# A change to a kernel

A Trainium2 kernel in Tile. Each change is traced through the code before it is run; then its result is given, and at the end why.

## The inputs

From the reference program:

~~~python
D_MODEL = 1024
BATCH = 1
SEQ = 256
DEPTH = 1
GRID_W = 64
CTX_LEN = 256
ATTN_WIDTH = 512
N_HEADS = 8
N_KV_HEADS = 2
HEAD_DIM = ATTN_WIDTH // N_HEADS
KV_REP = N_HEADS // N_KV_HEADS
KV_WIDTH = N_KV_HEADS * HEAD_DIM
CONV_WIDTH = D_MODEL - ATTN_WIDTH
CONV_HEADS = 8
CONV_K = 3
MIX_WIDTH = ATTN_WIDTH + CONV_WIDTH
IN_COLS = ATTN_WIDTH + 2 * KV_WIDTH + 3 * CONV_WIDTH
ROPE_THETA = 10000.0
ROPE_AXIS_DIM = HEAD_DIM // 2
ROPE_FREQS = ROPE_AXIS_DIM // 2
Q_BLOCK = 128
N_GROUPS = 4
EXPERTS_PER_GROUP = 8
N_EXPERTS = N_GROUPS * EXPERTS_PER_GROUP
TOP_K = 2
D_EXPERT = 768
MOE_BLOCK = 128
N_MOD = 6
EPS = 1e-6
CHUNK = 64
D_FF = 2816
FFN_RES_WEIGHT = 0.5
ADA_SUBLAYERS = 3
ADA_WIDTH = ADA_SUBLAYERS * 3 * D_MODEL
MLA_HEADS = 8
MLA_Q_RANK = 256
MLA_KV_RANK = 128
MLA_NOPE = 64
MLA_ROPE = 32
MLA_V = 64
CA_HEADS = 8
CA_HEAD_DIM = 64
CA_LEFT_CHUNKS = 8
CA_BAND = CA_LEFT_CHUNKS + 1
MAX_REL_DIST = 256
CA_WIDTH = CA_HEADS * CA_HEAD_DIM
NEG_INF = -1e30
def setup_inputs(seed=0):
    out = dict(first_inputs(seed))
    for name, value in second_inputs(seed + 1).items():
        if name != "x":
            out[name + "_2"] = value
    return out
def setup_inputs(seed=0):
    import zlib
    import numpy as np
    out = dict(_drawn_inputs(seed))
    spreads = {}
    factors = {'norm1_g': 4.949,
     'q_norm_g': 8.0,
     'k_norm_g': 8.0,
     'attn_out_g': 6.32,
     'conv_out_g': 8.0,
     'norm2_g': 4.715,
     'final_g': 2.836,
     'mla_q_norm_2': 8.0,
     'mla_kv_norm_2': 2.829,
     'rel_bias_2': 4.384,
     'ffn2_norm_2': 3.848}
    for name, (base, spread) in spreads.items():
        noise = np.random.default_rng([zlib.crc32(name.encode()), seed]).standard_normal(out[name].shape)
        drawn = base * np.exp(spread * noise) if base else spread * noise
        out[name] = __import__('jax').numpy.asarray(drawn.astype(out[name].dtype))
    for name, factor in factors.items():
        out[name] = (out[name] * factor).astype(out[name].dtype)
    return out
~~~

## The kernel

This version passes the check below. Parts that the changes do not touch are left out, as marked.

~~~python
import math
from contextlib import ExitStack
import numpy as np
import concourse.bass as bass
import concourse.tile as tile
from concourse import mybir
from concourse.bass import ds
from concourse._compat import with_exitstack
F32 = mybir.dt.float32
F32R = mybir.dt.float32r
I32 = mybir.dt.int32
AF = mybir.ActivationFunctionType
OP = mybir.AluOpType
AX = mybir.AxisListType
PSUM = bass.MemoryType.PSUM
DRAM = bass.MemoryType.DRAM
P = 128
D = 1024
KD = D // P
T = 256
EPS = 1e-6
NEG = -1e30
THETA = 10000.0
SCRATCH = 1024
_COLS = {}
def _const_table():
    parts = []
    def add(name, a):
        a = np.asarray(a, np.float32)
        _COLS[name] = (sum(p.shape[1] for p in parts), a.shape[1])
        parts.append(a)
# ... lines 32 to 50 left out
    return np.concatenate(parts, axis=1).astype(np.float32), n_keep
CONST, N_KEEP = _const_table()
_VEC = {}
def _layout(inputs):
    parts = []
    def add(name, *vs):
        a = np.concatenate([np.reshape(v, (-1, P)) for v in vs], axis=0).T
        _VEC[name] = (sum(p.shape[1] for p in parts), a.shape[1])
        parts.append(a)
    I = inputs
# ... lines 61 to 79 left out
    wgr = np.concatenate([I["w_group"][0], I["w_router"][0]], axis=1)
    wgr = np.reshape(wgr, (KD, P, 36)).transpose(1, 0, 2)
# ... lines 82 to 89 left out
def tile_kernel(ctx: ExitStack, tc: tile.TileContext, A: dict, out: bass.AP, dbg=None):
    nc = tc.nc
    SB = dict(reuse_waits="tile")
    def dump(name, t):
        if dbg and name in dbg:
            nc.sync.dma_start(dbg[name], t)
    psum = {}
    def cut(**tags):
        if psum:
            psum["stack"].close()
        psum.clear()
        psum["stack"] = ExitStack()
        ctx.push(psum["stack"].__exit__)
        psum["pool"] = psum["stack"].enter_context(
            tc.tile_pool(name="psum_" + "_".join(tags), bufs=1, space=PSUM, **SB))
        psum["tags"] = tags
    def bank(tag, name):
        return psum["pool"].tile([P, 512], F32, tag=tag, bufs=psum["tags"][tag], name=name)
    def acc_bank(name="acc"):
        return bank("acc", name)
    def mm_bank(name="mm"):
        return bank("mm", name)
    def tp_bank(name="tp"):
        return bank("tp", name)
    cut(mm=6, tp=2)
    def split(hi, lo, src, eng=None):
        nc.scalar.copy(hi, src)
        (eng or nc.vector).tensor_tensor(lo, src, hi.bitcast(F32), op=OP.subtract)
    def mm3(o, sh, sl, mh, ml, start, stop):
        nc.tensor.matmul(o, sh, mh, start=start, stop=False)
        nc.tensor.matmul(o, sh, ml, start=False, stop=False)
        nc.tensor.matmul(o, sl, mh, start=False, stop=stop)
    keep = ctx.enter_context(tc.tile_pool(name="keep", bufs=1))
    small = ctx.enter_context(tc.tile_pool(name="small", bufs=2))
    K = keep.tile([P, N_KEEP], F32, name="K")
    nc.scalar.dma_start(K, A["konst"][:, 0:N_KEEP])
    def kc(name):
        o, n = _COLS[name]
        return K[:, o:o + n]
    ident = kc("ident")
    NV = sum(n for _, n in _VEC.values())
    VEC = keep.tile([P, NV], F32, name="VEC")
    nc.sync.dma_start(VEC, A["vec"])
    def gcol(name):
        o, n = _VEC[name]
        return VEC[:, o:o + n]
    eps = keep.tile([P, 1], F32, name="eps")
    nc.vector.memset(eps, EPS)
    ones = keep.tile([P, P], F32, name="ones")
    nc.gpsimd.memset(ones, 1.0)
    S24 = keep.tile([P, 24], F32, name="S24")
    nc.scalar.activation(S24, VEC[:, 0:24], AF.Silu)
    sc1_, sc2_ = S24[:, 0:8], S24[:, 16:24]
    X = keep.tile([P, 2, D], F32, name="X")
    mods = keep.tile([P, 6, KD], F32, name="mods")
    wides = {}
    def open_wide():
        wides["stack"] = ExitStack()
        ctx.push(wides["stack"].__exit__)
        wides["pool"] = wides["stack"].enter_context(tc.tile_pool(name="wide", bufs=1, **SB))
    def wide(shape, tag, name=None):
        return wides["pool"].tile(shape, F32, tag=tag, bufs=dict(tmp=2, dg=4, full=2, sq=4)[tag], name=name or tag)
    def load_part(pool, W, part):
        raws = []
        for q in range(2):
            raw = pool.tile([P, 4, D], F32, tag="raw", name="raw")
            nc.sync.dma_start(raw, W[q * 512:(q + 1) * 512, part * D:(part + 1) * D]
                              .rearrange("(k p) n -> p k n", p=P))
            raws.append(raw)
        return raws
    def gemv(*args):
        for R in gemv_steps(*args):
            pass
        return R
    def gemv_steps(raws, sT, bias=None, R=None):
        ps = mm_bank("gv")
        if R is None:
            R = wide([P, 512], "tmp", "R")
# ... lines 168 to 180 left out
    def all_sums(acc):
        ps = mm_bank("gv")
        R = wide([P, 512], "tmp", "R")
        for j in range(4):
            nc.tensor.matmul(ps[32 * j:32 * j + 32, :256], ones[:, 0:32], acc[:, 256 * j:256 * j + 256],
                             start=True, stop=True, tile_position=(0, 32 * j))
        nc.scalar.copy(R[:, 0:256], ps[:, :256])
        return R
    def gemv_cols(R):
        tp = tp_bank()
        for half in range(2):
            nc.tensor.transpose(tp[:, half * P:(half + 1) * P], R[:, half * P:(half + 1) * P], ident)
        return tp[:, 0:256].rearrange("p (h m) -> p h m", h=2)
    def jh(c):
        return c.rearrange("p (j h) -> p h j", h=2)
    def gemv_mod(R, dst, b, g=None, col=0):
        nc.vector.tensor_tensor(jh(dst), gemv_cols(R)[:, :, col:col + 97:32], jh(b), op=OP.add)
        if g is not None:
            nc.vector.scalar_tensor_tensor(dst, dst, 1.0, g, op0=OP.add, op1=OP.mult)
    def gemv_modp(R, dst, b, g=None):
        R, m = R[:, 0:256], R[:, 256:512]
        qk = lambda a: a.rearrange("p (q k) -> p q k", k=KD)
        nc.vector.tensor_tensor(qk(m), qk(R), ka("dsel")[:, :, None].to_broadcast([P, 32, KD]), op=OP.mult)
        nc.vector.tensor_reduce(dst, m.rearrange("p (q k) -> p k q", k=KD), axis=AX.X, op=OP.add)
        nc.vector.tensor_tensor(dst, dst, b, op=OP.add)
        if g is not None:
            nc.vector.scalar_tensor_tensor(dst, dst, 1.0, g, op0=OP.add, op1=OP.mult)
    def row_sums(*args):
        for k in row_sums_steps(*args):
            pass
    def row_sums_steps(raws, s, acc, brow=None):
        nc.scalar.activation(acc, raws[0][:, 0], AF.Copy, scale=s[:, 0:1])
        if brow is not None:
            r, row = brow
            nc.vector.tensor_tensor(acc[r:r + 1], acc[r:r + 1], row, op=OP.add)
        for k in range(1, KD):
            nc.vector.scalar_tensor_tensor(acc, raws[k // 4][:, k % 4], s[:, k:k + 1], acc, op0=OP.mult, op1=OP.add)
            yield k
    def sum_cols(acc, dst, b, g=None):
        gemv_mod(all_sums(acc), dst, b, g)
    def sum_bcast(acc):
        for n in sum_bcast_steps(acc):
            pass
    def sum_bcast_steps(acc):
        for n in range(2):
            ns = slice(512 * n, 512 * n + 512)
            ps = mm_bank("bc")
            nc.tensor.matmul(ps, ones, acc[:, ns], start=True, stop=True)
            nc.scalar.copy(acc[:, ns], ps)
            yield n
    def keep_warm(n, src, bank=acc_bank):
        ps = bank("warm")
        for i in range(n):
            nc.tensor.matmul(ps[:, 0:src.shape[-1]], ident, src, start=True, stop=True)
    dry = small.tile([P, 1], F32, name="dry", bufs=1)
    junk = small.tile([P, 512], mybir.dt.bfloat16, name="junk", bufs=1)
    def sumsq(dst, src):
        nc.scalar.activation(junk[:, 0:src.shape[-1]], src, AF.Square, accum_out=dst)
    def diag(r):
        dg = wide([P, P], "dg")
        nc.vector.tensor_scalar(dg, ident, r, None, op0=OP.mult)
        return dg
    def row_rstd(x, r=None):
        s2 = small.tile([P, 2], F32, tag="s2", bufs=4, name="s2")
        if r is None:
            r = small.tile([P, 1], F32, tag="rs", bufs=4, name="rs")
        sumsq(s2[:, 0:1], x[:, 0:512])
        nc.vector.tensor_scalar(s2[:, 0:1], s2[:, 0:1], 1.0 / D, EPS, op0=OP.mult, op1=OP.add)
        sumsq(s2[:, 1:2], x[:, 512:1024])
        nc.scalar.activation(r, s2[:, 1:2], AF.Sqrt, bias=s2[:, 0:1], scale=1.0 / D)
        nc.vector.reciprocal(r, r)
        return r
    def scale_split(hi, lo, src, sc, sh, pool_lo=False):
        full = wide([P, T], "full")
        nc.scalar.activation(hi, src, AF.Identity, bias=sh, scale=sc)
        nc.vector.tensor_scalar(full, src, sc, sh, op0=OP.mult, op1=OP.add)
        (nc.gpsimd if pool_lo else nc.vector).tensor_tensor(lo, full, hi.bitcast(F32), op=OP.subtract)
    def norm_banks(*tags):
        return [bank(tag, "xT") for tag in tags]
    def norm_T(banks, x, t, n, s2=None):
        if s2 is not None:
            sumsq(s2[:, t, n:n + 1], x[:, t, 512 * n:512 * n + 512])
        for k in range(4 * n, 4 * n + 4):
            o = (k % 2) * T + t * P
            nc.tensor.transpose(banks[k // 2][:, o:o + P], x[:, t, k * P:(k + 1) * P], ident)
    def rstd(r, s2, t):
        nc.vector.tensor_scalar(s2[:, t, 0:1], s2[:, t, 0:1], 1.0 / D, EPS, op0=OP.mult, op1=OP.add)
        nc.scalar.activation(r, s2[:, t, 1:2], AF.Sqrt, bias=s2[:, t, 0:1], scale=1.0 / D)
    def norm_rows(rb, r, t):
        nc.vector.reciprocal(r, r)
        nc.tensor.matmul(rb[:, t * P:(t + 1) * P], ones, diag(r), start=True, stop=True)
    def norm_out(banks, rb, scol, bcol, hi, lo):
        rbs = wide([P, T], "sq", "rbs")
        nc.scalar.copy(rbs, rb[:, 0:T])
        fulls = []
        for k in range(KD + 1):
# ... lines 277 to 287 left out
    g_keep = ctx.enter_context(tc.tile_pool(name="g_keep", bufs=1, **SB))
    GT2 = g_keep.tile([P, D], F32, name="GT2")
    GS2 = g_keep.tile([P, D], F32, name="GS2")
    SH2 = g_keep.tile([P, D], F32, name="SH2")
    G1 = g_keep.tile([P, D], F32, name="G1")
    R5 = GT2[:, 768:1024]
    gs2p = g_keep.tile([P, KD], F32, name="gs2p")
    sh2p = g_keep.tile([P, KD], F32, name="sh2p")
    rs = g_keep.tile([P, 2], F32, name="rs")
    open_wide()
    st_ak = ExitStack()
    ak = st_ak.enter_context(tc.tile_pool(name="ak", bufs=1, **SB))
    wgr = ak.tile([P, KD, 36], F32, name="wgr")
    Lc = ak.tile([P, 36], F32, name="Lc")
    def ka(name):
        o, n = _COLS[name]
        return KA[:, o - N_KEEP:o - N_KEEP + n]
    GT1 = G1
    hc = [ak.tile([P, KD, T], F32R, name=n) for n in ("hch", "hcl")]
    mhi, mlo = hc
    qs_ = ak.tile([P, 8, T], F32R, name="qs_")
    C = ak.tile([P, 2, D], F32, name="C")
    KA = ak.tile([P, CONST.shape[1] - N_KEEP], F32, name="KA")
    oT = C[:, 0].rearrange("p (i t) -> p i t", i=4)
    cv = C[:, 1].rearrange("p (i t) -> p i t", i=4)
# ... lines 313 to 316 left out
    rq = ak.tile([P, 2, 4, 2], F32, name="rq")
    st_ring = ExitStack()
    ring = st_ring.enter_context(tc.tile_pool(name="ringA", bufs=5, side="right", **SB))
    st_a1 = ExitStack()
    a1 = st_a1.enter_context(tc.tile_pool(name="a1", bufs=1, **SB))
    nc.sync.dma_start(C, A["ctx"][0].rearrange("(t p) d -> p t d", p=P))
    nc.sync.dma_start(X, A["x"][0].rearrange("(t p) d -> p t d", p=P))
    nc.scalar.dma_start(KA, A["konst"][:, N_KEEP:])
    nc.scalar.dma_start(wgr, A["wgr"])
    Wm, Bm = A["w_mod"][0], A["b_mod"]
    Wa, Ba = A["w_ada_2"][0], A["b_ada_2"]
    BR = ak.tile([P, D], F32, name="BR")
    def brow(j):
        return 32 * j, BR[32 * j:32 * j + 1]
    parts = {i: load_part(ring, Wm, i) for i in range(2)}
    nc.scalar.dma_start(BR[0:97:32, :], Bm[0, 2 * D:6 * D].rearrange("(j n) -> j n", j=4))
    sT1, sT2 = (ak.tile([P, KD, 32], F32, name=f"sT{i}") for i in (1, 2))
    nc.vector.tensor_copy(sT2, sc2_[:, :, None].to_broadcast([P, KD, 32]))
    for i in range(2):
        nc.vector.tensor_copy(sT1[:, :, 16 * i:16 * i + 16], S24[:, 8 * i:8 * i + 8, None].to_broadcast([P, 8, 16]))
    big = a1.tile([P, 16, T], F32, name="big")
    xT = big.rearrange("p (k s) t -> p k s t", s=2)
    for s_, src in ((0, C), (1, X)):
        dg = [diag(row_rstd(src[:, t])) for t in range(2)]
        for k in range(0, KD, 2):
            ps = mm_bank("xT")
            for kk in range(2):
                for t in range(2):
                    nc.tensor.matmul(ps[:, kk * T + t * P:kk * T + (t + 1) * P],
                                     src[:, t, (k + kk) * P:(k + kk + 1) * P], dg[t], start=True, stop=True)
            nc.scalar.copy(xT[:, k:k + 2, s_], ps.rearrange("p (k t) -> p k t", k=2))
    cols = a1.tile([P, 2, 2, KD], F32, name="cols")
    for part in range(2):
        R = gemv(parts.pop(part), sT1)
        v = gemv_cols(R)
        keep_warm((28, 14)[part], R[:, 0:P], mm_bank)
        for i in range(2):
            dst = cols[:, part, i]
            nc.vector.tensor_tensor(jh(dst), v[:, :, 16 * i:16 * i + 97:32], jh(gcol(f"b_mod{part}")), op=OP.add)
            if part:
                nc.vector.scalar_tensor_tensor(dst, dst, 1.0, gcol("norm1_g"), op0=OP.add, op1=OP.mult)
    nc.vector.tensor_copy(sT1[:, :, 16:32], sT1[:, :, 0:16])
    Win = A["w_in"][0]
    gates = [big[:, 4 * i:4 * i + 4] for i in range(3)]
    kv_raw = big[:, 12:16].rearrange("p (a b) t -> p a b t", a=2)
    def load_cols(c0, n, W=Win, pool=None):
        raw = (pool or ring).tile([P, KD, n], F32, tag="raw", name="raw")
        nc.sync.dma_start(raw, W[:, c0:c0 + n].rearrange("(k p) n -> p k n", p=P))
        return raw
    def proj_tile(pool, src, h, o, eng=None):
        wh = pool.tile([P, KD, P], F32R, tag="wh", bufs=2, name="wh")
        wl = pool.tile([P, KD, P], F32R, tag="wl", bufs=2, name="wl")
        if len(src.shape) == 4:
            v = lambda w: w.rearrange("p k (two d) -> p k two d", two=2)
        else:
            v = lambda w: w
        split(v(wh), v(wl), src, eng)
        for hh, oo in zip(h, o):
            for k in range(KD):
                mm3(oo, wh[:, k], wl[:, k], hh[0][:, k], hh[1][:, k], k == 0, k == KD - 1)
    def head_stats(tiles, pool):
        ps = mm_bank("hs")
        for i, sq in enumerate(tiles):
            nc.tensor.matmul(ps[32 * i:32 * i + 32, :T], ka("ind"), sq, start=True, stop=True,
                             tile_position=(0, 32 * i))
        return ps
    def head_rinv(ps, n):
        nc.scalar.activation(rinv[0:32 * n], ps[0:32 * n, :T], AF.Sqrt, bias=eps[0:32 * n])
        nc.vector.reciprocal(rinv[0:32 * n], rinv[0:32 * n])
    def head_bcast(i, n):
        ps = mm_bank("hb")
        nc.tensor.matmul(ps[:, :T], ka(f"bsel{i}")[0:32 * n], rinv[0:32 * n], start=True, stop=True)
        return ps[:, :T]
    def square(src, eng=None):
        sq = wide([P, T], "sq")
        if eng is None:
            nc.scalar.activation(sq, src, AF.Square)
        else:
            eng.tensor_tensor(sq, src, src, op=OP.mult)
        return sq
    def rope(dst, src, cos, sin, pool):
        ps = mm_bank("sw")
        nc.tensor.matmul(ps[:, :T], kc("perm"), src, start=True, stop=True)
        t1 = pool.tile([P, T], F32, tag="rp1", bufs=2, name="rp1")
        t2 = pool.tile([P, T], F32, tag="rp2", bufs=2, name="rp2")
        nc.gpsimd.tensor_tensor(t1, src, cos, op=OP.mult)
        nc.vector.tensor_tensor(t2, ps[:, :T], sin, op=OP.mult)
        nc.gpsimd.tensor_tensor(dst, t1, t2, op=OP.add)
    rawkv = load_cols(512, 256)
    raw_q = load_cols(0, 512)
    hx = [a1.tile([P, KD, T], F32R, name=n) for n in ("hxh", "hxl")]
    for i, h in ((1, hc), (0, hx)):
        for k in range(KD):
            scale_split(h[0][:, k], h[1][:, k], xT[:, k, 1 - i], cols[:, 1, i, k:k + 1], cols[:, 0, i, k:k + 1],
                        k % 3 == 2)
    parts[2] = load_part(ring, Wm, 2)
    for s_ in range(2):
        ps = mm_bank("kv")
        proj_tile(a1, rawkv[:, :, s_ * P:(s_ + 1) * P], [hc, hx], [ps[:, 0:T], ps[:, T:2 * T]], nc.gpsimd)
        nc.scalar.copy(kv_raw[:, s_], ps.rearrange("p (a t) -> p a t", a=2))
    raw_g = {1: load_cols(1280, 512)}
    qg = ak.tile([P, 1], F32, name="qg")
    nc.vector.tensor_scalar(qg, gcol("q_norm_g"), 0.125, None, op0=OP.mult)
    sqs = []
    def q_tile(i):
        ps = mm_bank("q")
        proj_tile(a1, raw_q.rearrange("p k (two i d) -> p k i two d", two=2, i=4)[:, :, i], [hx], [ps[:, 0:T]])
        sqs.append(square(ps[:, :T]))
        qn = a1.tile([P, T], F32, tag="qn", bufs=2, name="qn")
        nc.scalar.activation(qn, ps[:, :T], AF.Copy, scale=qg)
        return qn
    def q_stack(i, src):
        for half in range(2):
            nat, oth = slice(64 * half, 64 * half + 64), slice(64 - 64 * half, 128 - 64 * half)
            nc.scalar.copy(qs_[nat, 4 * half + i], src[nat])
            nc.vector.tensor_tensor(qs_[oth, 4 * half + i], src[nat], qs_[nat, 4 * half + i].bitcast(F32),
                                    op=OP.subtract)
    def q_rope(i):
        rope(qns[i], qns[i], ka("cos1"), ka("sin1"), a1)
        q_stack(i, qns[i])
    def k_stack(c, src):
        cs = slice(c * T, (c + 1) * T)
        for half in range(2):
            nat, oth = slice(64 * half, 64 * half + 64), slice(64 - 64 * half, 128 - 64 * half)
            nc.scalar.copy(khh[nat, half, cs], src[nat])
            nc.scalar.copy(khh[oth, half, cs], src[nat])
            nc.vector.tensor_tensor(klz[nat, half, cs], src[nat], khh[nat, half, cs].bitcast(F32), op=OP.subtract)
    for half in range(2):
        oth = slice(64 - 64 * half, 128 - 64 * half)
        nc.vector.tensor_scalar(klz[oth, half], ones[oth, 0:1].to_broadcast([64, 512]), 0.0, None, op0=OP.mult)
    qns = [q_tile(0)]
    ps = head_stats([square(kv_raw[:, 0, a], nc.gpsimd) for a in range(2)], a1)
    head_rinv(ps, 2)
    qns.append(q_tile(1))
    q_rope(0)
    kg = gcol("k_norm_g")
    kn0 = a1.tile([P, T], F32, tag="kn", bufs=1, name="kn0")
    nc.vector.scalar_tensor_tensor(kn0, kv_raw[:, 0, 0], kg, head_bcast(0, 2), op0=OP.mult, op1=OP.mult)
    k_stack(0, kn0)
    kn = a1.tile([P, T], F32, tag="kn", bufs=1, name="kn")
    nc.vector.scalar_tensor_tensor(kn, kv_raw[:, 0, 1], kg, head_bcast(1, 2), op0=OP.mult, op1=OP.mult)
    qns.append(q_tile(2))
    q_rope(1)
    rope(kn, kn, ka("cos1"), ka("sin1"), a1)
    k_stack(1, kn)
    qns.append(q_tile(3))
    row_sums(parts.pop(2), sc1_, GT1, brow(0))
    q_rope(2)
    tp = tp_bank()
    for src in range(2):
        for t in range(2):
            a = 2 * src + t
            nc.tensor.transpose(tp[:, a * P:(a + 1) * P], kv_raw[:, 1, src, t * P:(t + 1) * P], ident)
    nc.vector.tensor_copy(vtok, tp.rearrange("p (a d) -> p a d", a=4))
    raw_g[2] = load_cols(1792, 512)
    parts[3] = load_part(ring, Wm, 3)
    cw = gcol("conv_w")
    for g in (1, 2, 0):
        raw = raw_g.pop(g)
        for i in range(4):
            if g == 1 and i == 1:
# ... lines 478 to 490 left out
            else:
                nc.scalar.copy(gates[g][:, i], ps[:, :T])
        if g == 1:
            raw_g[0] = load_cols(768, 512)
            R3 = gemv(parts.pop(3), sT1)
            sh2c = ak.tile([P, KD], F32, name="sh2c")
            gemv_mod(R3, sh2c, gcol("b_mod3"))
            gemv_modp(R3, sh2p, gcol("b_mod3p"))
            ps = head_stats(sqs, a1)
            qs = a1.tile([P, T], F32, tag="kn", bufs=1, name="qs")
            nc.vector.tensor_copy(qs, ps[:, :T])
            tp = tp_bank()
            for t in range(2):
                nc.tensor.transpose(tp[:, t * P:(t + 1) * P], qs[:, t * P:(t + 1) * P], ident)
            for t in range(2):
                nc.scalar.activation(rq[:, t], tp[:, t * P:(t + 1) * P].rearrange("p (i m) -> p i m", i=4)[:, :, 0:2],
                                     AF.Sqrt, bias=eps)
            nc.vector.reciprocal(rq, rq)
        elif g == 2:
            parts[4] = load_part(ring, Wm, 4)
    st_a1.close()
    st_ao = ExitStack()
    ao = st_ao.enter_context(tc.tile_pool(name="ao", bufs=1, **SB))
    st_ao2 = ExitStack()
    ao2 = st_ao2.enter_context(tc.tile_pool(name="ao2", bufs=1, **SB))
    wo_raw = [[pool.tile([P, 4, 512], F32, name=f"wo_raw{n}{q}") for q in (1, 0)][::-1] for n, pool in ((0, ao2), (1, ao))]
    Wo = A["w_out"][0]
    def load_wo(q, n):
        ns = slice(n * 512, (n + 1) * 512)
        w = wo_raw[n][q]
        if q:
            nc.sync.dma_start(w, Wo[512:1024, ns].rearrange("(k p) n -> p k n", p=P))
        else:
            for half in range(2):
                nc.sync.dma_start(w[64 * half:64 * half + 64],
                                  Wo[256 * half:256 * half + 256, ns].rearrange("(i p) n -> p i n", p=64))
    load_wo(1, 0)
    parts[5] = load_part(ring, Wm, 5)
    row_sums(parts.pop(4), sc1_, GS2)
    load_wo(1, 1)
    load_wo(0, 0)
    load_wo(0, 1)
    parts[6] = load_part(ring, Wa, 0)
    sh_f1 = mods[:, 0]
    sc_f1 = mods[:, 1]
    sh_mx = mods[:, 2]
    parts[7] = load_part(ring, Wa, 1)
    def merge_heads(*args):
        for i in merge_steps(*args):
            pass
    def merge_steps(src, base, g, sqs):
        head_rinv(head_stats(sqs, ao), 4)
        for i in range(4):
            m = wide([P, T], "full")
            nc.vector.scalar_tensor_tensor(m, src[:, i], gcol(g)[:, i:i + 1], head_bcast(i, 4),
                                           op0=OP.mult, op1=OP.mult)
            split(mhi[:, base + i], mlo[:, base + i], m)
            yield i
    cut(S=3, o=1, tp=2, mm=2)
    st_at = ExitStack()
    at = st_at.enter_context(tc.tile_pool(name="at", bufs=1, **SB))
    sqs, pes, PTs = [], [], []
    def scores(i, t, half):
        S = bank("S", "S")
        q = qs_[:, 4 * half + i, t * P:(t + 1) * P]
        nc.tensor.matmul(S, q, khh[:, half], start=True, stop=False)
        nc.tensor.matmul(S, q, klz[:, half], start=False, stop=True)
        r = rq[:, t, i, half:half + 1]
        nm = small.tile([P, 2], F32, tag="nm", bufs=4, name="nm")
        nc.vector.tensor_reduce(nm[:, 0:1], S, axis=AX.X, op=OP.max, negate=True)
        nc.vector.tensor_tensor(nm[:, 0:1], nm[:, 0:1], r, op=OP.mult)
        pe = at.tile([P, 512], F32, tag="pe", bufs=4, name="pe")
        nc.scalar.activation(pe, S, AF.Exp, bias=nm[:, 0:1], scale=r, accum_out=nm[:, 1:2])
# ... lines 564 to 566 left out
    def turn(i, t, half):
        if t == half == 0:
            PTs[:] = [at.tile([P, 4, T], F32, tag="PT", bufs=4, name="PT") for half in range(2)]
        pe, tb = pes.pop(0), tp_bank("pT")
        for kt in range(4):
            nc.tensor.transpose(tb[:, kt * P:(kt + 1) * P], pe[:, kt * P:(kt + 1) * P], ident)
        nc.scalar.copy(PTs[half][:, :, t * P:(t + 1) * P], tb.rearrange("p (k q) -> p k q", k=4))
        if t == half == 1:
            o = bank("o", "o")
            for kt in range(4):
                for half in range(2):
# ... lines 578 to 580 left out
            sqs.append(square(oT[:, i]))
    oc = _COLS["cos1"][0] - N_KEEP
    ws = KA[:, oc:oc + KD * 36].rearrange("p (k n) -> p k n", k=KD)
    gs2c = ak.tile([P, KD], F32, name="gs2c")
    R7 = wide([P, 512], "tmp", "R")
    cv_sq = [square(cv[:, i], nc.gpsimd) for i in range(4)]
    def meanwhile():
        yield from merge_steps(cv, 4, "conv_out_g", cv_sq)
        yield from sum_bcast_steps(GT1)
        nc.vector.tensor_tensor(ws, wgr, sh2c[:, :, None].to_broadcast([P, KD, 36]), op=OP.mult)
        R4 = all_sums(GS2)
        gemv_mod(R4, gs2c, gcol("b_mod4"), gcol("norm2_g"))
        gemv_modp(R4, gs2p, gcol("b_mod4p"), gcol("norm2_gp"))
        nc.vector.tensor_tensor(wgr, wgr, gs2c[:, :, None].to_broadcast([P, KD, 36]), op=OP.mult)
        yield
        rows = row_sums_steps(parts.pop(6), sc2_, SH2)
        for k in gemv_steps(parts.pop(5), sT1, brow(3), R5):
            if k is not None:
                next(rows, None)
            yield
        ps = mm_bank("lc")
        for k in range(KD):
            nc.tensor.matmul(ps[:, 0:36], ones, ws[:, k], start=(k == 0), stop=(k == KD - 1))
        nc.vector.tensor_copy(Lc, ps[:, 0:36])
        yield from gemv_steps(parts.pop(7), sT2, None, R7)
        gemv_mod(R7, sc_f1, gcol("b_ada1"), gcol("ffn1_norm_2"))
        sum_cols(SH2, sh_f1, gcol("b_ada0"))
    more = meanwhile()
# ... lines 609 to 616 left out
    for a in more:
        pass
    st_ring.close()
    dump("oT", oT)
    merge_heads(oT, 0, "attn_out_g", sqs)
    st_at.close()
    cut(S=2, o=1, tp=2, mm=1, acc=2)
    def add_acc(t, n, acc, gate, scale=1.0, eng=nc.vector):
        ns = slice(n * 512, (n + 1) * 512)
        tmp = wide([P, 512], "tmp")
        nc.vector.scalar_tensor_tensor(tmp, acc, scale, gate[:, ns], op0=OP.mult, op1=OP.mult)
        eng.tensor_tensor(X[:, t, ns], X[:, t, ns], tmp, op=OP.add)
    xT2 = C.rearrange("p a (k t) -> p (a k) t", t=T)
    s2 = small.tile([P, 2, 2], F32, name="s2r", bufs=1)
    Lp = []
    def logits(n):
        if n == 0:
            Lp.extend((mm_bank("Lp"), bank("o", "Lp")))
        for t in range(2):
            sumsq(s2[:, n, t:t + 1], X[:, t, 512 * n:512 * n + 512])
        for t in range(2):
            ps = bank("S", "xT2")
            for kk in range(4):
                k = 4 * n + kk
                nc.tensor.transpose(ps[:, kk * P:(kk + 1) * P], X[:, t, k * P:(k + 1) * P], ident)
            for i, copy in enumerate((nc.scalar.copy, nc.vector.tensor_copy)):
                copy(xT2[:, 4 * n + 2 * i:4 * n + 2 * i + 2, t * P:(t + 1) * P],
                     ps[:, 2 * i * P:2 * i * P + 2 * P].rearrange("p (k t) -> p k t", k=2))
    def logits_mm(n):
        for t in range(2):
            for k in range(4 * n, 4 * n + 4):
                nc.tensor.matmul(Lp[t][:, 0:36], xT2[:, k, t * P:(t + 1) * P], wgr[:, k],
                                 start=(k == 0), stop=(k == KD - 1))
    order = [4, 5, 6, 7, 0, 1, 2, 3]
    for n in range(2):
        ns = slice(n * 512, (n + 1) * 512)
        accs = [acc_bank(f"wo{t}") for t in range(2)]
        ws = []
        for a, k in enumerate(order):
            i = 4 * (a % 2)
            wh, wl = (qs_[:, i + b:i + b + 2].rearrange("p a t -> p (a t)") for b in (0, 2))
            split(wh, wl, wo_raw[n][k // 4][:, k % 4])
            ws.append((a, k, wh, wl))
            if a != 6:
                for t in range(2):
                    ts = slice(t * P, (t + 1) * P)
                    for b, kk, wh, wl in ws:
                        mm3(accs[t], mhi[:, kk, ts], mlo[:, kk, ts], wh, wl, b == 0, b == 7)
                ws = []
            if n == 1 and a == 2:
# ... lines 667 to 670 left out
        for t in range(2):
            add_acc(t, n, accs[t], GT1)
        if n == 0:
            st_ao2.close()
    logits(1)
    V = nc.vector
# ... lines 677 to 680 left out
    L = small.tile([P, 2, 36], F32, name="L", bufs=1)
# ... lines 682 to 688 left out
    ORDER = (4,3,2,5,6,1,0,7,8,9,11,10,13,12)
    epools = [st_e.enter_context(tc.tile_pool(name=f"e{i}", bufs=1, side="right", **SB)) for i in range(len(ORDER))]
# ... lines 691 to 693 left out
    def load_piece():
        e, i = divmod(n_e[0], 6)
        if e < 32:
            W, n = Ws[i // 2]
            n //= 2
            w = epools[ORDER[n_e[0] % len(ORDER)]].tile([P, n, 3072 // n], F32, tag="ew", name="ew")
            n_e[0] += 1
            v = W[e].rearrange("(p k) n -> p k n", p=P)[:, n * (i % 2):n * (i % 2) + n]
            cuts = (0, 2, 3) if e == 31 and i == 5 else (0, n)
            for a, b in zip(cuts, cuts[1:]):
                nc.sync.dma_start(w[:, a:b], v[:, a:b])
            pieces.append(w)
    with tc.manual_schedule(engines={mybir.EngineType.SP}):
        for i in range(len(ORDER)):
            load_piece()
    tabs = ctx.enter_context(tc.tile_pool(name="tabs", bufs=1, **SB))
    B = tabs.tile([P, 8, T], F32, name="B")
    COS = tabs.tile([P, T], F32, name="COS")
    SIN = tabs.tile([P, T], F32, name="SIN")
    m_keep = st_e.enter_context(tc.tile_pool(name="m_keep", bufs=1, **SB))
    slot = m_keep.tile([P, 2, 32], F32, name="slot")
    Wt = m_keep.tile([P, 2, 32], F32, name="Wt")
    iota = m_keep.tile([P, 32], F32, name="iota")
    nc.gpsimd.iota(iota, pattern=[[1, 32]], base=-1000, channel_multiplier=0, allow_small_or_imprecise_dtypes=True)
    nblk = m_keep.tile([P, 1], I32, name="nblk")
    cut(acc=4, mm=3, tp=1)
    me = st_e.enter_context(tc.tile_pool(name="me", bufs=2, **SB))
    flat, n_st = B.rearrange("p h t -> p (h t)"), [0]
    def st(n):
        n_st[0] += 2 * n
        return flat[:, n_st[0] - 2 * n:n_st[0]].rearrange("p (t n) -> p t n", t=2)
    def ge(a):
        return a.rearrange("p t (g e) -> p t g e", g=4)
# ... lines 727 to 752 left out
    rk = mm_bank("rk")
    nc.tensor.matmul(rk[:, 0:32], kc("tri"), A12[:, 0], start=True, stop=True)
    nc.tensor.matmul(rk[:, 32:64], kc("tri"), A12[:, 1], start=True, stop=False)
    nc.tensor.matmul(rk[:, 32:64], ones, A12[:, 0], start=False, stop=True)
# ... lines 757 to 780 left out
    FG = SH2
# ... lines 782 to 784 left out
    def prep(g):
        oh = me.tile([P, 2, 4, 32], F32, name="oh")
        ohr = me.tile([P, 2, 4, 32], F32, name="ohr", bufs=1)
# ... lines 788 to 791 left out
        xg = me.tile([P, KD, P], F32, name="xg", bufs=1)
# ... lines 793 to 802 left out
    def back(g, oh):
        nc.gpsimd.tensor_tensor(oh, oh, Wt[:, :, 4 * g:4 * g + 4, None].to_broadcast([P, 2, 4, 32]), op=OP.mult)
        ws = me.tile([P, T], F32, name="ws")
        tp = tp_bank()
        for t in range(2):
            nc.tensor.transpose(tp[:, t * P:(t + 1) * P], oh[:, t].rearrange("p a s -> p (a s)"), ident)
        nc.vector.tensor_copy(ws, tp[:, :T])
        return ws
    def load_bias():
        rb = A["rel"]
        nc.sync.dma_start(B, bass.AP(tensor=rb.tensor, offset=rb.offset, ap=[[1, P], [512, 8], [1, T]]))
    def turn_bias():
        for h in range(0, 8, 2):
            ps = mm_bank("bw")
            nc.tensor.matmul(ps, kc("anti"), B[:, h:h + 2].rearrange("p h t -> p (h t)"), start=True, stop=True)
            nc.vector.tensor_copy(B[:, h:h + 2], ps.rearrange("p (h t) -> p h t", h=2))
        nc.vector.tensor_tensor(B[:, :, 192:256], B[:, :, 192:256],
                                kc("mask")[:, None, :].to_broadcast([P, 8, 64]), op=OP.add)
    def angles():
        V = nc.vector
# ... lines 823 to 842 left out
    def load_fg():
        nc.sync.dma_start(FG, A["final_g"][None, :].to_broadcast([P, D]))
# ... lines 845 to 848 left out
    for g in range(8):
        xg, oh = nxt
        ya = yas[g % 2]
        for a in range(4):
# ... lines 853 to 855 left out
            work = me.tile([P, 192], F32, name="sg"), *(me.tile([P, 6, 32], F32, name=n) for n in ("h", "hT"))
# ... lines 857 to 880 left out
    r1 = tabs.tile([P, 2], F32, name="r1")
    tail(ctx, tc, nc, A, out, dump, dict(
        X=X, small=small, kc=kc, ident=ident, gcol=gcol, sc2_=sc2_, row_sums=row_sums, sum_cols=sum_cols, sum_bcast=sum_bcast, B=B, COS=COS, SIN=SIN,
        load_part=load_part, ones=ones, row_rstd=row_rstd, norm_T=norm_T, norm_banks=norm_banks, norm_rows=norm_rows, norm_out=norm_out, rstd=rstd, sumsq=sumsq, rope=rope, mm3=mm3, split=split, mm_bank=mm_bank,
        tp_bank=tp_bank, acc_bank=acc_bank, eps=eps, load_cols=load_cols, SB=SB, diag=diag, macc=macc, dry=dry, keep_warm=keep_warm, FG=FG, wide=wide, r1=r1,
        sh_f1=sh_f1, sc_f1=sc_f1, square=square, mods=mods, G1=G1, GT2=GT2, GS2=GS2, SH2=SH2, add_acc=add_acc, cut=cut, bank=bank))
def expert(nc, work, mm_bank, xg, wg, wu, wd, dsts, gain):
# ... lines 888 to 902 left out
        row = wd(b)
# ... lines 904 to 906 left out
    for j in range(4):
        nc.vector.tensor_tensor(dsts[j], y[32 * j:32 * j + 32, 0:256],
                                gain[32 * j:32 * j + 32], op=OP.mult)
def overflow(tc, nc, places, nblk, A, Xp, rs, gs2p, sh2p, slot, Wt, iota, ident, macc, gain, mm_bank, tp_bank):
    Wg, Wu, Wd = A["w_gate"][0], A["w_up"][0], A["w_down"][0]
    w0, w1, B, COS, SIN = places
# ... lines 913 to 943 left out
                def rows(W, w):
                    v = W[ds(e, 1)].rearrange("e (p k) n -> p (e k) n", p=P)
                    def load(k):
                        piece = (w0, w1)[k % 2][:, 0:w]
                        nc.sync.dma_start(piece, v[:, k, :])
                        return piece
                    return load
# ... lines 951 to 956 left out
def tail(ctx, tc, nc, A, out, dump, H):
# ... lines 958 to 962 left out
    mm_bank, tp_bank, acc_bank, load_cols = (H[n] for n in ("mm_bank", "tp_bank", "acc_bank", "load_cols"))
    cut, bank = H["cut"], H["bank"]
    V = nc.vector
    t0 = ctx.enter_context(tc.tile_pool(name="t0", bufs=1, side="right", **SB))
    hh = t0.tile([P, KD, T], F32R, name="hh")
    hl = t0.tile([P, KD, T], F32R, name="hl")
    oA = [t0.tile([P, 4, T], F32R, name=n) for n in ("oAh", "oAl")]
    mods, G1, G2 = H["mods"], H["G1"], H["GT2"]
    ring = ctx.enter_context(tc.tile_pool(name="ringT", bufs=3, side="right", **SB))
    Wa, Ba = A["w_ada_2"][0], A["b_ada_2"]
    sc2_ = H["sc2_"]
    load_part, row_sums, sum_cols, sum_bcast = (H[n] for n in ("load_part", "row_sums", "sum_cols", "sum_bcast"))
    def ada(plan, pool):
        pieces = []
        todo = [(p[1], k) for p in plan for k in range(KD)]
        def load():
            if todo:
                part, k = todo.pop(0)
                piece = pool.tile([P, D], F32, tag="ap", bufs=3, name="ap")
                nc.sync.dma_start(piece, Wa[k * P:(k + 1) * P, part * D:(part + 1) * D])
                pieces.append(piece)
# ... lines 984 to 1003 left out
    def load_up(Wi, c):
        raw = ring.tile([P, KD, 2, 256], F32, tag="raw", name="raw")
        for s in range(2):
            c0 = s * 2816 + c * 256
            nc.sync.dma_start(raw[:, :, s], Wi[:, c0:c0 + 256].rearrange("(k p) n -> p k n", p=P))
        return raw
    def gate_up(w):
        pg = mm_bank("pg")
        for s in range(2):
            for k in range(KD):
                mm3(pg[:, s * T:(s + 1) * T], w[s][0][:, k], w[s][1][:, k], hh[:, k], hl[:, k], k == 0, k == KD - 1)
        return pg
    def ffn(Wi, Wo, gate, plan, rate, then, first=None, pre=None, last=None):
        with tc.tile_pool(name="ffn", bufs=2, side="right", **SB) as fp:
# ... lines 1018 to 1021 left out
            first_of = {n: fp.tile(sh, dt, tag=n, name=n) for n, (sh, dt) in places.items()}
            def ftile(n):
                return first_of.pop(n, None) or fp.tile(places[n][0], places[n][1], tag=n, name=n)
            def load(c, raw=None):
                raw = raw or load_up(Wi, c)
                rd = ftile("rawd")
                nc.sync.dma_start(rd, Wo[c * 256:(c + 1) * 256, :].rearrange("(f p) n -> p f n", p=P))
                raws[c] = raw, rd
            def wtile():
                return ftile("wh"), ftile("wl")
            def split_up(w, c, f, s, eng=None):
                split(w[0][:, :, s], w[1][:, :, s], raws[c][0][:, :, s, f * P:(f + 1) * P], eng)
            ahead_of = {}
            def up_w(c, f):
                if f == 0:
                    load(c)
                wt = ahead_of[c, f] = wtile()
                for s in range(2):
                    split_up(wt, c, f, s)
# ... lines 1041 to 1059 left out
            def down_w(c, f):
                dh, dl = ftile("dh"), ftile("dl")
                split(dh, dl, raws[c][1][:, f])
                return dh, dl
            def down(c, f, gh, gl, dh, dl, t, n):
                ts, ns = slice(t * P, (t + 1) * P), slice(n * 512, (n + 1) * 512)
                mm3(accs[t][n], gh[:, ts], gl[:, ts], dh[:, ns], dl[:, ns],
                    c == 0 and f == 0, c == 10 and f == 1)
# ... lines 1068 to 1080 left out
            def ending():
                ws.extend(down_w(*d) for d in ((10, 0), (10, 1)))
                if last is not None:
                    more.append(last(wtile))
                    next(more[0])
# ... lines 1086 to 1119 left out
    rt = small.tile([P, 2], F32, name="rt", bufs=1)
    s2 = small.tile([P, 2, 2], F32, name="s2t", bufs=1)
    sa = small.tile([P, 2, 2], F32, name="sa", bufs=1)
    CHAIN = {mybir.EngineType.Activation, mybir.EngineType.DVE}
    nb = {}
    def closing():
        for t in range(2):
            V.tensor_scalar(X[:, t], X[:, t], r1[:, t:t + 1], None, op0=OP.mult)
    def ahead(t, n, tags=("mm", "mm", "mm", "tp"), rb="acc"):
        i = nb["i"] = nb.get("i", -1) + 1
        if i == 0:
# ... lines 1131 to 1143 left out
    def mixed(scol, bcol):
        norm_out(nb["banks"], nb["rb"], scol, bcol, hh, hl)
    W = A["w_in_2"][0]
# ... lines 1147 to 1174 left out
        def start(t, n):
            ns = slice(n * 512, (n + 1) * 512)
            V.tensor_tensor(X[:, t, ns], macc[t][n], FG[:, ns], op=OP.mult)
            sumsq(sa[:, t, n:n + 1], macc[t][n])
            norm_T(banks, X, t, n)
        def sq_v(t):
            sq = wide([P, 512], "tmp")
            V.scalar_tensor_tensor(sq, X[:, t, 512:1024], 1.0, X[:, t, 512:1024], op0=OP.mult, op1=OP.mult,
                                   accum_out=s2[:, t, 1:2])
        def sums(t):
            a, b = sa[:, t, 0:1], sa[:, t, 1:2]
            V.tensor_tensor(a, a, b, op=OP.add)
            V.tensor_scalar(b, a, EPS / D, EPS * EPS, op0=OP.mult, op1=OP.add)
            V.scalar_tensor_tensor(b, s2[:, t, 1:2], 1.0 / D, b, op0=OP.mult, op1=OP.add)
            nc.scalar.activation(rt[:, t:t + 1], s2[:, t, 0:1], AF.Sqrt, bias=b, scale=1.0 / D)
# ... lines 1190 to 1211 left out
    cut(acc=3, mm=2, po=1, tp=2)
    st_mp = ExitStack()
    mp = st_mp.enter_context(tc.tile_pool(name="mix", bufs=1, **SB))
    oB = [mp.tile([P, 4, T], F32R, name=n) for n in ("oBh", "oBl")]
    cq = mp.tile([P, 4, T], F32, name="cq")
    ck = mp.tile([P, 4, T], F32, name="ck")
    sga = mp.tile([P, KD, T], F32, name="sga")
    vA, vB = (H[n].rearrange("p (t n) -> p t n", t=2) for n in ("GS2", "SH2"))
    def wpair(shape=(KD, P)):
        return [mp.tile([P] + list(shape), F32R, tag=t, bufs=3, name=t) for t in ("wh", "wl")]
    def project(raw, c, dst, M=P):
        for i in range(M // P):
            wh, wl = wpair()
            split(wh, wl, raw[:, :, c + i * P:c + (i + 1) * P])
            for k in range(KD):
                mm3(dst[:, i * T:(i + 1) * T], wh[:, k], wl[:, k], hh[:, k], hl[:, k], k == 0, k == KD - 1)
    def halves(ps):
        return ps.rearrange("p (a t) -> p a t", a=2)
# ... lines 1230 to 1238 left out
        ps = [acc_bank("cv") for t in range(2)]
# ... lines 1240 to 1262 left out
    def fill(n=1):
        for i in range(n):
            next(fills, None)
    st_ml = ExitStack()
    ml = st_ml.enter_context(tc.tile_pool(name="mla", bufs=1, **SB))
    lat = ml.tile([P, 3, T], F32, name="lat")
    kpr = ml.tile([P, T], F32, name="kpr")
# ... lines 1270 to 1273 left out
    raw = ring.tile([P, 2560], F32, tag="raw", name="raw")
# ... lines 1275 to 1280 left out
    lin = ml.tile([P, T], F32, tag="rp1", bufs=2, name="lin")
    rql = ml.tile([P, 2], F32, name="rql")
    kr = kpr
    rope(kr, kpr, COS, SIN, ml)
    ps = mm_bank("lm")
# ... lines 1286 to 1300 left out
    q96 = ml.tile([96, 8, T], F32, name="q96")
    k96 = ml.tile([96, 8, T], F32, name="k96")
    for i in range(2):
        ps = acc_bank("qp")
# ... lines 1305 to 1308 left out
        qp = ml.tile([P, T], F32, tag="qp", bufs=2, name="qp")
# ... lines 1310 to 1315 left out
        ps = acc_bank("qn")
# ... lines 1317 to 1329 left out
        ps = acc_bank("va")
        nc.tensor.matmul(ps, lat[:, 2, t * P:(t + 1) * P], ukv[:, :, 64:128], start=True, stop=True)
        nc.scalar.copy(vA[:, t], ps)
    SEG = ((0, slice(0, P)), (1, slice(P, P + T)))
    def weigh(i, score, bias, scale=None):
        pes = []
        for a in range(2):
            h = 2 * i + a
            S = mm_bank("S")
# ... lines 1339 to 1341 left out
            pe = mp.tile([P, 384], F32, tag="pe", bufs=4, name="pe")
            src = bias(pe, S, h)
            m3 = small.tile([P, 4], F32, tag="m3", bufs=4, name="m3")
# ... lines 1345 to 1357 left out
    def attend(i, pes, v, o):
        PTs = []
        for pe in pes:
# ... lines 1361 to 1363 left out
            PT = mp.tile([P, 384], F32, tag="PT", bufs=2, name="PT")
# ... lines 1365 to 1379 left out
    def bias_a(pe, S, h):
        for c in (64, 320):
            V.tensor_tensor(S[:, c:c + 64], S[:, c:c + 64], mask, op=OP.add)
        return S[:, 0:384]
    def bias_b(pe, S, h):
        V.tensor_tensor(pe[:, 0:P], S[:, 0:P], B[:, h, P:T], op=OP.add)
        V.tensor_tensor(pe[:, P:384], S[:, P:384], B[:, h], op=OP.add)
        return pe
    def score_a(h):
        return q96[:, h], k96[:, h]
    def score_b(h):
        hp = slice(64 * (h % 2), 64 * (h % 2) + 64)
        return cq[hp, h // 2], ck[hp, h // 2]
    def heads(weights, v, o):
        pes = weights(0)
        fill()
        for i in range(1, 4):
            nxt = weights(i)
            attend(i - 1, pes, v, o)
            pes = nxt
            fill()
        attend(3, pes, v, o)
# ... lines 1402 to 1404 left out
    mo = st_mo.enter_context(tc.tile_pool(name="mixo", bufs=1, **SB))
    sg[1] = mo.tile([P, KD, T], F32, name="sgb")
# ... lines 1407 to 1409 left out
    for br, (Wb, o) in enumerate(((A["w_branch_a_2"][0], oA), (A["w_branch_b_2"][0], oB))):
        raw = ring.tile([P, 4, D], F32, tag="raw", name="raw")
# ... lines 1412 to 1426 left out
    for n in range(2):
        raw = ring.tile([P, KD, 512], F32, tag="raw", name="raw")
# ... lines 1429 to 1431 left out
    for n in range(2):
        accs = [acc_bank(f"wo{t}") for t in range(2)]
# ... lines 1434 to 1441 left out
        if n == 1:
            for s in range(2):
                pre[1].append([mo.tile([P, KD, P], F32R, tag=t, bufs=2, name=t) for t in ("ph", "pl")])
# ... lines 1445 to 1453 left out
    cut(acc=4, mm=3, tp=1)
# ... lines 1455 to 1459 left out
    def close(t, n):
        ns = slice(512 * n, 512 * n + 512)
        sumsq(s2[:, t, n:n + 1], X[:, t, ns])
        if t == 1:
            rstd(rt[:, n:n + 1], s2, n)
            if n == 0:
                nc.gpsimd.tensor_tensor(X[:, t, ns], X[:, t, ns], fg[:, ns], op=OP.mult)
        if t + n == 2:
            for i in range(2):
                r = rt[:, i:i + 1]
                V.reciprocal(r, r)
                for m in (1, 0):
                    ms = slice(512 * m, 512 * m + 512)
                    if i == 1 and m == 0:
                        nc.scalar.activation(X[:, i, ms], X[:, i, ms], AF.Copy, scale=r)
                    else:
                        V.scalar_tensor_tensor(X[:, i, ms], X[:, i, ms], r, fg[:, ms], op0=OP.mult, op1=OP.mult)
                    nc.sync.dma_start(out[0, i * P:(i + 1) * P, ms], X[:, i, ms])
# ... lines 1478 to 1480 left out
_INS = ['x', 'ctx', 'w_mod', 'b_mod', 'w_in', 'w_out', 'norm2_g', 'w_gate', 'w_up', 'w_down', 'final_g', 'positions_2',
        'w_ada_2', 'b_ada_2', 'ffn1_w_in_2', 'ffn1_w_out_2', 'w_in_2', 'mla_w_uq_2', 'mla_w_ukv_2',
        'w_branch_a_2', 'w_branch_b_2', 'w_out_2', 'ffn2_w_in_2', 'ffn2_w_out_2', 'final_norm_2']
_OUTS = [((1, 256, 1024), 'float32')]
def kernel(**inputs):
# ... lines 1486 to 1495 left out
    for name, a in named:
        arrays[f"in_{name}_dram"] = a
        args[name] = nc.dram_tensor(f"in_{name}_dram", a.shape, _mybir.dt.from_np(a.dtype),
                                    kind="ExternalInput").ap()
    shape, dtype = _OUTS[0]
    out = nc.dram_tensor("out_0_dram", shape, _mybir.dt.from_np(_np.dtype(dtype)), kind="ExternalOutput").ap()
# ... lines 1502 to 1506 left out
~~~

## The check

Each version is built for the chip and then run in the instruction-level simulator with its race detector on. The run must end, and the outputs must be finite and agree with the reference within bounds. A version can fail by a data race, a semaphore race, a deadlock, NaN or inf, wrong values, a read of memory that it has not written, or a refusal by the build. The simulator fills memory that was never written with NaN and refuses most reads of bytes that still belong to an earlier tile. Tile gives a tile its slot at its first write; tiles of one tag take their slots in the order in which the code first writes them, while other ready work may be reordered; a deadlock over slots is found when the kernel is built.

## Change 1, to the kernel above

~~~diff
--- before.py
+++ after.py
@@ -303,6 +303,7 @@
         o, n = _COLS[name]
         return KA[:, o - N_KEEP:o - N_KEEP + n]
     GT1 = G1
+    R2 = GT1[:, 768:1024]
     hc = [ak.tile([P, KD, T], F32R, name=n) for n in ("hch", "hcl")]
     mhi, mlo = hc
     qs_ = ak.tile([P, 8, T], F32R, name="qs_")
@@ -321,15 +322,12 @@
     a1 = st_a1.enter_context(tc.tile_pool(name="a1", bufs=1, **SB))
     nc.sync.dma_start(C, A["ctx"][0].rearrange("(t p) d -> p t d", p=P))
     nc.sync.dma_start(X, A["x"][0].rearrange("(t p) d -> p t d", p=P))
-    nc.scalar.dma_start(KA, A["konst"][:, N_KEEP:])
-    nc.scalar.dma_start(wgr, A["wgr"])
     Wm, Bm = A["w_mod"][0], A["b_mod"]
     Wa, Ba = A["w_ada_2"][0], A["b_ada_2"]
     BR = ak.tile([P, D], F32, name="BR")
     def brow(j):
         return 32 * j, BR[32 * j:32 * j + 1]
     parts = {i: load_part(ring, Wm, i) for i in range(2)}
-    nc.scalar.dma_start(BR[0:97:32, :], Bm[0, 2 * D:6 * D].rearrange("(j n) -> j n", j=4))
     sT1, sT2 = (ak.tile([P, KD, 32], F32, name=f"sT{i}") for i in (1, 2))
     nc.vector.tensor_copy(sT2, sc2_[:, :, None].to_broadcast([P, KD, 32]))
     for i in range(2):
@@ -404,6 +402,9 @@
         nc.gpsimd.tensor_tensor(dst, t1, t2, op=OP.add)
     rawkv = load_cols(512, 256)
     raw_q = load_cols(0, 512)
+    nc.sync.dma_start(KA, A["konst"][:, N_KEEP:])
+    nc.sync.dma_start(wgr, A["wgr"])
+    nc.sync.dma_start(BR[0:97:32, :], Bm[0, 2 * D:6 * D].rearrange("(j n) -> j n", j=4))
     hx = [a1.tile([P, KD, T], F32R, name=n) for n in ("hxh", "hxl")]
     for i, h in ((1, hc), (0, hx)):
         for k in range(KD):
@@ -445,6 +446,7 @@
         oth = slice(64 - 64 * half, 128 - 64 * half)
         nc.vector.tensor_scalar(klz[oth, half], ones[oth, 0:1].to_broadcast([64, 512]), 0.0, None, op0=OP.mult)
     qns = [q_tile(0)]
+    gemv(parts.pop(2), sT1, brow(0), R2)
     ps = head_stats([square(kv_raw[:, 0, a], nc.gpsimd) for a in range(2)], a1)
     head_rinv(ps, 2)
     qns.append(q_tile(1))
@@ -460,7 +462,6 @@
     rope(kn, kn, ka("cos1"), ka("sin1"), a1)
     k_stack(1, kn)
     qns.append(q_tile(3))
-    row_sums(parts.pop(2), sc1_, GT1, brow(0))
     q_rope(2)
     tp = tp_bank()
     for src in range(2):
@@ -586,7 +587,14 @@
     cv_sq = [square(cv[:, i], nc.gpsimd) for i in range(4)]
     def meanwhile():
         yield from merge_steps(cv, 4, "conv_out_g", cv_sq)
-        yield from sum_bcast_steps(GT1)
+        for n in range(2):
+            ps = mm_bank("g1")
+            for i in range(2):
+                j = 2 * n + i
+                nc.tensor.matmul(ps[:, 256 * i:256 * i + 256], ka(f"bsel{j}")[32 * j:32 * j + 32],
+                                 R2[32 * j:32 * j + 32], start=True, stop=True, tile_position=(32 * j, 0))
+            nc.scalar.copy(GT1[:, 512 * n:512 * n + 512], ps)
+            yield
         nc.vector.tensor_tensor(ws, wgr, sh2c[:, :, None].to_broadcast([P, KD, 36]), op=OP.mult)
         R4 = all_sums(GS2)
         gemv_mod(R4, gs2c, gcol("b_mod4"), gcol("norm2_g"))
@@ -620,7 +628,6 @@
     dump("oT", oT)
     merge_heads(oT, 0, "attn_out_g", sqs)
     st_at.close()
-    cut(S=2, o=1, tp=2, mm=1, acc=2)
     def add_acc(t, n, acc, gate, scale=1.0, eng=nc.vector):
         ns = slice(n * 512, (n + 1) * 512)
         tmp = wide([P, 512], "tmp")
@@ -635,7 +642,7 @@
         for t in range(2):
             sumsq(s2[:, n, t:t + 1], X[:, t, 512 * n:512 * n + 512])
         for t in range(2):
-            ps = bank("S", "xT2")
+            ps = tp_bank("xT2")
             for kk in range(4):
                 k = 4 * n + kk
                 nc.tensor.transpose(ps[:, kk * P:(kk + 1) * P], X[:, t, k * P:(k + 1) * P], ident)
@@ -650,7 +657,7 @@
     order = [4, 5, 6, 7, 0, 1, 2, 3]
     for n in range(2):
         ns = slice(n * 512, (n + 1) * 512)
-        accs = [acc_bank(f"wo{t}") for t in range(2)]
+        accs = [bank("S", f"wo{t}") for t in range(2)]
         ws = []
         for a, k in enumerate(order):
             i = 4 * (a % 2)
~~~

### Trace

1. The hunks, in order.
- Adds `R2 = GT1[:, 768:1024]`, a view of the last 256 columns of `G1`.
- Removes the scalar-queue loads of `KA` and `wgr`.
- Removes the scalar-queue load of `BR[0:97:32, :]`.
- Issues those three loads on `nc.sync`, after `raw_q`.
- Adds `gemv(parts.pop(2), sT1, brow(0), R2)` after `q_tile(0)`: one `mm` bank, two `raw` slots of `ringA`.
- Removes `row_sums(parts.pop(2), sc1_, GT1, brow(0))`.
- Replaces `sum_bcast_steps(GT1)` with four K=32 matmuls at row tiles 0, 32, 64, 96, two per `mm` bank.
- Removes `cut(S=2, o=1, tp=2, mm=1, acc=2)`.
- `xT2` banks move from tag `S` to `tp`.
- `wo` accumulators move from tag `acc` to `S`.

2. Moved loads. Is anything read before its load? Between the old and new places stand the `xT` loop, `gemv` without bias, `gemv_cols` and `keep_warm`. The printed lines there use `ident`, `VEC` and `S24`, not `ka(...)`. The first printed `KA` read is `ka("ind")` in `head_stats`, after the new place. `wgr` is first read in `meanwhile`. `BR` is first passed at the new `gemv`, also later than its load. Source and destination are both fp32, so an SP-queue DMA is legal. The loads precede all their printed readers.

3. Ring slots, `bufs=5`, tag `raw`. The order of first writes is parts 0 and 1 (tiles 1 to 4), `rawkv` (5), `raw_q` (6), part 2 (7, 8), `raw_g[1]` (9), `raw_g[2]` (10), part 3 (11, 12).
- Tile 6 needs one of tiles 1 to 5 released; the readers of tiles 1 to 4 are the first two `gemv` calls, which need no `KA`. So `KA`, traced after tile 6, blocks nothing that tile 6 needs.
- After tile 9 the live tiles are at most 5 to 9, five slots.
- Part 2 is now released earlier than before, so tiles 10 to 12 find slots sooner.

No cycle forms over the ring.

4. The new `gemv`. The body of `gemv_steps` is left out. `sT1` by then has `sT1[:, :, 16:32]` overwritten with columns 0:16, so all 32 columns carry `sc1_`. The argument shape matches `gemv_steps(raws, sT, bias, R)`: `R2` is [128, 256], and `brow(0)` gives `(0, BR[0:1])`. By the readers `gemv_mod` (`col:col + 97:32`) and `all_sums`, partition group j of `R[:, 0:256]` holds output columns 256j to 256j+255. How the bias row at partition 0 enters the sum is in the unseen lines. `GT1[:, 768:1024]` gets its first write here, before any reader.

5. Operands of the broadcast matmuls. `lhsT = ka(f"bsel{j}")[32j:32j+32]` and `rhs = R2[32j:32j+32]` both start at partition 32j, and `tile_position=(32 * j, 0)` names that row. The output starts at PSUM partition 0, column tile 0. `head_bcast` writes `ps[:, :T]` from `bsel{i}`, so M is 128. N is 256 fp32, within one bank. `bsel0` to `bsel3` exist, as `head_bcast(i, 4)` runs i up to 3. Tile position and start partitions agree as the Trainium skill, page "TensorE: Matmul & The Clock Gate", requires. The weights inside `bsel` come from `_const_table`, which is left out, so whether each output equals one copy of the row cannot be formed from the printed lines.

6. Aliasing of `R2` with the copy target. Is `R2` overwritten before it is read?
- n=0: the matmuls j=0,1 read `GT1[0:32, 768:1024]` and `GT1[32:64, 768:1024]`; the copy writes `GT1[:, 0:512]`, disjoint from `R2`.
- n=1: j=2,3 read `GT1[64:96, 768:1024]` and `GT1[96:128, 768:1024]`; the copy writes `GT1[:, 512:1024]`.

That last copy reads `ps`, which j=2,3 produce, and j=0,1 come before them on TensorE, where matmuls complete in program order. All four reads end before the overwrite. After it all 1024 columns are written for `add_acc`.

7. The bank of the broadcast matmuls. `ps = mm_bank("g1")` stands outside the `i` loop, and `bank` makes a [128, 512] fp32 tile, 2 KiB per partition, one bank.
- n=0, i=0: row tile 0 writes bytes 0 to 1023 on all 128 partitions.
- n=0, i=1: row tile 32 writes bytes 1024 to 2047 of the same bank, the same four quadrants.
- n=1: row tiles 64 and 96 do the same in the next `mm` slot.

The written-bits are harmless: each matmul has `start=True, stop=True`, the second clears bits but not data, and nothing accumulates.

Does anything keep the two writes apart in time? They are neighbours on TensorE. Tile gives two TensorE instructions on one tile queue order only, with no semaphore. Program order fixes start and end order, but matmuls in distinct row groups run at the same time, a few nanoseconds apart. The Trainium skill, page "PSUM — Partial Sum Buffer", states that different row tiles may not access one bank at the same time, that software must synchronise them, and that such a pair raises the collision error. Disjoint columns do not help, since the unit is bank by quadrant. No line between the two matmuls waits: the `nc.scalar.copy` follows both, and `yield` follows the copy.

The similar loops differ: `all_sums` and `head_stats` use `tile_position=(0, 32 * j)`, column tiles on disjoint quadrants, which may share a bank. The new loop is an unordered pair of writes to one bank, first at n=0.

8. Removed `cut`. The pool stays `S=3, o=1, tp=2, mm=2`, 8 banks. Slot reuse within each tag now orders the accesses.
- `accs` for n=0 take two `S` slots. For n=1, `wo0` takes the third, and `wo1` waits for n=0's `wo0`, released by `add_acc(0, 0, ...)`, earlier in program order.
- `Lp` takes one `mm` slot and the `o` slot, free once the attention output is copied.
- `xT2` takes the two `tp` slots, each released by its two copies.
- No printed line between here and `cut(acc=4, mm=3, tp=1)` asks for `acc`; lines 667 to 670, 677 to 680, 682 to 688 and 691 to 693 are left out.

On the printed lines every slot wait ends at an earlier instruction.

9. Weighing. The loads, ring slots, aliasing and bank budget close. The values of `bsel` and the bias path stay open, but a wrong finite value there would show only in the final comparison. The row-tile pair in step 7 is present in the code on every schedule in which the two matmuls have no wait between them, and it is met during attention, before any output. The operands themselves are legal, so a refusal at build is less likely than a report at run time. The forecast is a PSUM bank conflict between the row-tile 0 and row-tile 32 matmuls in the first `g1` bank.

Verdict before the run: it fails with a data race (chance of passing: 17 in 100).

### Result

The version failed with a data race.

~~~text
PsumBankConflict: PSUM bank conflict (core 0): PE WRITE(g1_1359) and the earlier PE WRITE(g1_1359) both use PSUM bank 4, partitions 0-31, and nothing orders them: the earlier instruction is PE instruction #740 and engine PE is only synchronized with PE instructions through #727. PSUM collision: two Tensor Engine matmuls from different row tiles (stationary operands at SBUF partitions 0 and 32, tiling mode 32x128) write the same PSUM bank quadrant (partitions 0-127 and 0-127) without ordering. The PE array runs different row tiles of one tiling mode concurrently; on trn2 this is NRT error 1004 (PSUM_COLLISION) at 4 or more fp32 columns per matmul and silently wrong sums at 1-2 columns.
Prior Instruction I-1360 :  PE Matmult wait:S[DVE_49]>=143 out=[dt.float32@g1_1359_set:[[512, 128], [1, 256]]] in=[dt.float32@G1_84_set+768:[[1024, 32], [1, 256]], dt.float32@KA_100_set+32:[[1088, 32], [1, 128]]] start_tensor_calc=True stop_tensor_calc=True tile_size=(32, 128) tile_position=(0, 0) 
Current Instruction I-1361 :  PE Matmult out=[dt.float32@g1_1359_set+256:[[512, 128], [1, 256]]] in=[dt.float32@G1_84_set+33536:[[1024, 32], [1, 256]], dt.float32@KA_100_set+34976:[[1088, 32], [1, 128]]] start_tensor_calc=True stop_tensor_calc=True tile_size=(32, 128) tile_position=(32, 0)  update:S[PE_49]+=2
~~~

## Trying a fix

Step 7 found it: #1360 and #1361 are j=0 and j=1 of n=0, at row tiles 0 and 32, both writing `g1_1359` in bank 4 with no order between them. n=1 repeats the slip. A repair must remove the row tiling or give each row tile its own bank.

~~~diff
--- before.py
+++ after.py
@@ -592,6 +592,5 @@
             for i in range(2):
                 j = 2 * n + i
-                nc.tensor.matmul(ps[:, 256 * i:256 * i + 256], ka(f"bsel{j}")[32 * j:32 * j + 32],
-                                 R2[32 * j:32 * j + 32], start=True, stop=True, tile_position=(32 * j, 0))
+                nc.tensor.matmul(ps[:, 256 * i:256 * i + 256], ka(f"bsel{j}"), R2, start=True, stop=True)
             nc.scalar.copy(GT1[:, 512 * n:512 * n + 512], ps)
             yield
~~~

With K=128 every matmul uses the whole array, so no two row tiles meet in a bank. `head_bcast(i, 4)` already uses all 128 rows of `bsel{i}` to pick one group, so rows outside group j are likely zero. `R2` must be finite in all four groups, which the `gemv` likely writes. No bank is added, and the n=1 copy still follows every read of `R2`. The unseen values and bias path remain the risk. Chance of passing: 86 in 100.

The patched version passed the check.

The run confirms that full 128-row operands remove the conflict at both values of `n` in the simulator; the patched version was not run on a chip. The patch cures the fault and gives up only the four K=32 row tiles. "must remove the row tiling or give each row tile its own bank" is too narrow: a semaphore wait between the two writes would also do. Zero rows of `bsel{j}` outside group j were inferred from `head_bcast`, and a write to all four groups of `R2` was assumed of the left-out `gemv_steps`; the finite and agreeing outputs bear both out.

## Why change 1 failed

The deciding rule is in the Trainium skill, page "PSUM — Partial Sum Buffer": different row tiles of one tiling mode run concurrently and may not write one bank quadrant without synchronisation. The fault is real on a chip: 256 fp32 columns is above the 4 at which that page reports error 1004. Before the change `sum_bcast_steps` used `ones` over all 128 partitions, one matmul to a bank, so no row tiles met.

The trace in hindsight. Step 7 decided it. Step 4 took the layout of `R2` from `gemv_mod` and `all_sums`, which handle other `R` tiles (it calls both readers, but `all_sums` writes its `R`), `gemv_steps` being left out, and step 8 rested on left-out lines after the removed `cut`. Step 3's claim that the first two `gemv` calls need no `KA` also rests on `gemv_steps`, and its claim that tiles 10 to 12 find slots sooner is too wide: tile 10 can take a slot that one of tiles 1 to 5 left, without waiting for part 2. The message confirms step 5's M, N and start partitions for j=0 and j=1, and that the build accepted them. The patched version keeps the moved loads, the place of the new `gemv`, the `R2` alias and the removed `cut`, which supports steps 2, 3, 4, 6 and 8 in the simulator. The values from the sliced `bsel` form were not checked: the failing run stopped before any output, and the patched one uses the full form.

To carry over. When a change adds matmuls in different row tiles, check whether two of them write the same quadrant of one PSUM bank with no wait between them; disjoint columns of that quadrant do not separate row tiles.
